# A change to a kernel

A Trainium2 kernel in Tile for eight cores. Each change is traced through the code before it is run; then its result is given, and at the end why.

## The inputs

From the reference program:

~~~python
D_MODEL = 1024
BATCH = 1
SEQ = 512
DEPTH = 2
HEAD_DIM = 64
N_HEADS = D_MODEL // HEAD_DIM
A_KV_HEADS = 4
CMP_BLOCK = 32
CMP_STRIDE = 16
CMP_HIDDEN = 256
SEL_BLOCK = 64
N_SELECT = 16
WINDOW_A = 512
QUERY_BLOCK = 128
B_KV_HEADS = 2
WINDOW_B = 128
N_A_LAYERS = max(1, DEPTH // 2)
D_FF = 2816
CONV_WIDTH = 3
ROPE_THETA = 10000.0
EPS = 1e-6
NEG = -1e30
FORCE = 1e6
A_SPLIT = [N_HEADS * HEAD_DIM] + [A_KV_HEADS * HEAD_DIM] * 6 + [3 * N_HEADS]
A_IN_COLS = sum(A_SPLIT)
kernel_name = 'hybrid_nsa_swa_sink_yoco_convffn'
_drawn_inputs = setup_float32
def setup_float32(seed: int = 0) -> dict:
    key = jax.random.key(0)
    ks = jax.random.split(key, 18)
    d = D_MODEL
    n_a = N_A_LAYERS
    n_b = DEPTH - N_A_LAYERS
    f32 = jnp.float32
    def w(k, shape, fan_in):
        return jax.random.normal(k, shape, f32) * (fan_in ** -0.5)
    def gain(k, shape):
        return 1.0 + 0.02 * jax.random.normal(k, shape, f32)
    return {
        'x': jax.random.normal(ks[0], (BATCH, SEQ, d), f32),
        'norm_attn': gain(ks[1], (DEPTH, d)),
        'norm_ffn': gain(ks[2], (DEPTH, d)),
        'a_w_in': w(ks[3], (n_a, d, A_IN_COLS), d),
        'a_cmp_pos': 0.1 * jax.random.normal(ks[4], (n_a, 2, CMP_BLOCK, HEAD_DIM), f32),
        'a_cmp_w1': w(ks[5], (n_a, 2, CMP_BLOCK * HEAD_DIM, CMP_HIDDEN), CMP_BLOCK * HEAD_DIM),
        'a_cmp_w2': w(ks[6], (n_a, 2, CMP_HIDDEN, HEAD_DIM), CMP_HIDDEN),
        'a_w_out': w(ks[7], (n_a, d, d), d),
        'kv_norm': gain(ks[8], (d,)),
        'b_w_kv': w(ks[9], (d, 2 * B_KV_HEADS * HEAD_DIM), d),
        'b_w_q': w(ks[10], (n_b, d, d), d),
        'b_sinks': jax.random.normal(ks[11], (n_b, N_HEADS), f32),
        'b_w_out': w(ks[12], (n_b, d, d), d),
        'ffn_w_in': w(ks[13], (DEPTH, d, 2 * D_FF), d),
        'ffn_conv_w': w(ks[14], (DEPTH, CONV_WIDTH, 2 * D_FF), CONV_WIDTH),
        'ffn_conv_b': 0.02 * jax.random.normal(ks[15], (DEPTH, 2 * D_FF), f32),
        'ffn_w_out': w(ks[16], (DEPTH, D_FF, d), D_FF),
        'final_norm': gain(ks[17], (d,)),
    }
def setup_float32(seed=0):
    import zlib
    import numpy as np
    out = dict(_drawn_inputs(seed))
    spreads = {}
    factors = {'norm_attn': 7.632,
     'norm_ffn': 2.674,
     'kv_norm': 8.0,
     'b_sinks': 31.344,
     'ffn_conv_b': 2.68,
     'final_norm': 8.248}
    for name, (base, spread) in spreads.items():
        noise = np.random.default_rng([zlib.crc32(name.encode()), seed]).standard_normal(out[name].shape)
        drawn = base * np.exp(spread * noise) if base else spread * noise
        out[name] = jnp.asarray(drawn.astype(out[name].dtype))
    for name, factor in factors.items():
        out[name] = (out[name] * factor).astype(out[name].dtype)
    return out
def setup_inputs():
    return {k: jnp.asarray(v).astype(jnp.bfloat16) for k, v in setup_float32(0).items()}
~~~

## The kernel

This version passes the check below.

~~~python
from contextlib import ExitStack
import numpy as np
import ml_dtypes
import concourse.bass as bass
from concourse import mybir
dt = mybir.dt
ALU = mybir.AluOpType
AF = mybir.ActivationFunctionType
AX = mybir.AxisListType
BF, F16, F32 = dt.bfloat16, dt.float16, dt.float32
P = 128
T = 4
NCH = 2
CT = T // NCH
TK = CT * 16
CW = CT * 128
G8 = [list(range(8))]
NEG = -1e30
EPS = 1e-6
MT = [(0, 128), (128, 128), (256, 96)]
def input_shard_spec():
    return {}
def _tables():
    half = 32
    inv = np.float32(10000.0) ** (-np.arange(half, dtype=np.float32) / np.float32(half))
    ang = np.arange(512, dtype=np.float32)[:, None] * inv[None, :]
    cos = np.cos(ang).astype(np.float32).reshape(4, 128, 32).transpose(1, 0, 2)
    sin = np.sin(ang).astype(np.float32).reshape(4, 128, 32).transpose(1, 0, 2)
    sins = np.concatenate([-sin, sin], axis=2)
    cang = (np.arange(32, dtype=np.float32) * 16 + 31)[:, None] * inv[None, :]
    ccos = np.zeros((128, 32), np.float32)
    csin = np.zeros((128, 64), np.float32)
    ccos[:32] = 0.5 * np.cos(cang)
    csin[:32, :32] = -0.5 * np.sin(cang)
    csin[:32, 32:] = 0.5 * np.sin(cang)
    row = (np.arange(128) >= 31).astype(np.float32)[:, None]
    ident = np.eye(128, dtype=np.float32)
    c32 = np.concatenate(
        [cos.reshape(128, 128), sins.reshape(128, 256), ccos, csin, row, ident], axis=1
    )
    q = np.arange(128)[:, None]
    k = np.arange(128)[None, :]
    prev = np.where(k > q, 0.0, NEG)
    cur = np.where(k <= q, 0.0, NEG)
    cm = np.zeros((128, 4, 32))
    for t in range(4):
        e = np.arange(32)[None, :] * 16 + 31
        cm[:, t, :] = np.where(e <= t * 128 + q, 0.0, NEG)
    bfm = np.concatenate([ident, prev, cur, cm.reshape(128, 128)], axis=1).astype(ml_dtypes.bfloat16)
    sel = (np.arange(128)[:, None] % 16 == np.arange(16)[None, :]).astype(np.float16)
    f16m = np.concatenate([ident.astype(np.float16), sel], axis=1)
    c16 = np.concatenate([bfm, f16m.view(ml_dtypes.bfloat16)], axis=1)
    return np.ascontiguousarray(c32), np.ascontiguousarray(c16)
def kernel(tc, ins, outs):
    nc = tc.nc
    V, S, PE, PO, SY = nc.vector, nc.scalar, nc.tensor, nc.gpsimd, nc.sync
    dbg = ins.get("_dbg", {})
    pid = SY.partition_id()
    grp = pid // 2
    grpB = pid // 4
    c32, c16 = _tables()
    c32d = nc.inline_tensor(c32, name="c32")
    c16d = nc.inline_tensor(c16, name="c16")
    with tc.sbuf_pool(name="w", bufs=1) as wp, tc.sbuf_pool(name="a", bufs=1) as ap_, \
            tc.sbuf_pool(name="r", bufs=3) as rp, \
            tc.psum_pool(name="mm", bufs=3) as pmm, tc.psum_pool(name="ps", bufs=3) as pss, \
            tc.psum_pool(name="po", bufs=2) as poo, ExitStack() as es_:
        early = ExitStack()
        ep = early.enter_context(tc.sbuf_pool(name="e", bufs=1))
        def et(shape, d, name):
            return ep.tile(shape, d, name=name)
        def wt(shape, d, name):
            return wp.tile(shape, d, name=name)
        def mm(shape, d=F32, name="mm"):
            return pmm.tile(shape, d, name="mmt", tag="mm")
        def ds(a, n):
            return bass.ds(a, n)
        xs = [et([P, 1024], BF, f"x{t}") for t in range(T)]
        x2 = ins["x"][0]
        wA = et([P, 8, 518], BF, "wA")
        wv3 = ins["a_w_in"][0].rearrange("(k p) c -> p k c", p=P)
        k16 = wt([P, c16.shape[1]], BF, "k16")
        gn = wt([48, P], BF, "gn")
        def ld_wa(i):
            base = [1536, 2048, 1024, 1280, 1792, 2304][i]
            SY.dma_start(out=wA[:, :, 128 + 64 * i:192 + 64 * i], in_=wv3[:, :, ds(grp * 64 + base, 64)])
        wmt = wt([P, 512], BF, "wmt")
        PO.memset(wmt[:], 0.0)
        S.dma_start(out=k16[:], in_=c16d[:, :])
        SY.dma_start(out=wA[:, :, 0:128], in_=wv3[:, :, ds(pid * 128, 128)])
        S.dma_start(out=gn[0:16, :], in_=ins["norm_attn"][:, :].rearrange("l (k p) -> (l k) p", p=P))
        ld_wa(0)
        S.dma_start(out=gn[16:32, :], in_=ins["norm_ffn"][:, :].rearrange("l (k p) -> (l k) p", p=P))
        ld_wa(1)
        S.dma_start(out=gn[32:40, :], in_=ins["kv_norm"][:].rearrange("(k p) -> k p", p=P))
        S.dma_start(out=gn[40:48, :], in_=ins["final_norm"][:].rearrange("(k p) -> k p", p=P))
        for t in range(T):
            SY.dma_start(out=xs[t][:], in_=x2[t * P:(t + 1) * P, :])
        k32 = wt([P, c32.shape[1]], F32, "k32")
        SY.dma_start(out=k32[:], in_=c32d[:, :])
        for i in range(2, 6):
            ld_wa(i)
        SY.dma_start(out=wA[:, :, 512:518], in_=wv3[:, :, ds(pid * 6 + 2560, 6)])
        w1 = et([P, 32, 256], BF, "w1")
        for a in range(2):
            SY.dma_start(out=w1[64 * a:64 * a + 64, :, :],
                         in_=ins["a_cmp_w1"][0, a].rearrange("(i d) h -> d i h", d=64))
        posn = wt([32, 2, 64], BF, "posn")
        SY.dma_start(out=posn[:], in_=ins["a_cmp_pos"][0].rearrange("a i d -> i a d"))
        w2 = wt([P, 2, 2, 64], BF, "w2")
        for a in range(2):
            SY.dma_start(out=w2[:, a, :, :], in_=ins["a_cmp_w2"][0, a].rearrange("(h p) d -> p h d", p=P))
        xo = [wt([TK, 1024], BF, f"xo{c}") for c in range(NCH)]
        for t in range(T):
            SY.dma_start(out=xo[t // CT][16 * (t % CT):16 * (t % CT) + 16, :], in_=x2[ds(pid * 16 + t * P, 16), :])
        wo = [wt([P, 8, 1024], BF, "wo0"), None]
        SY.dma_start(out=wo[0][:], in_=ins["a_w_out"][0].rearrange("(k p) c -> p k c", p=P))
        fin = [wt([P, 8, 704], BF, "fin0"), None]
        fout = [wt([P, 3, 1024], BF, "fout0"), None]
        cvn = wt([8, 704], BF, "cvn")
        def load_ffn(l):
            v = ins["ffn_w_in"][l].rearrange("(k p) c -> p k c", p=P)
            for s in range(2):
                SY.dma_start(out=fin[l][:, :, 352 * s:352 * s + 352], in_=v[:, :, ds(pid * 352 + 2816 * s, 352)])
            o = ins["ffn_w_out"][l]
            SY.dma_start(out=fout[l][:, 0:2, :], in_=o[ds(pid * 352, 256), :].rearrange("(k p) c -> p k c", p=P))
            SY.dma_start(out=fout[l][0:96, 2, :], in_=o[ds(pid * 352 + 256, 96), :])
        for l in range(2):
            for s in range(2):
                SY.dma_start(out=cvn[4 * l:4 * l + 3, 352 * s:352 * s + 352],
                             in_=ins["ffn_conv_w"][l][:, ds(pid * 352 + 2816 * s, 352)])
                SY.dma_start(out=cvn[4 * l + 3:4 * l + 4, 352 * s:352 * s + 352],
                             in_=ins["ffn_conv_b"][l:l + 1, ds(pid * 352 + 2816 * s, 352)])
        load_ffn(0)
        wB = wt([P, 8, 256], BF, "wB")
        SY.dma_start(out=wB[:, :, 0:128], in_=ins["b_w_q"][0].rearrange("(k p) c -> p k c", p=P)[:, :, ds(pid * 128, 128)])
        bkv = ins["b_w_kv"][:, :].rearrange("(k p) c -> p k c", p=P)
        for s in range(2):
            SY.dma_start(out=wB[:, :, 128 + 64 * s:192 + 64 * s], in_=bkv[:, :, ds(grpB * 64 + 128 * s, 64)])
        snk = wt([P, 2], BF, "snk")
        SY.dma_start(out=snk[:], in_=ins["b_sinks"][0, ds(pid * 2, 2)].partition_broadcast(P))
        identb = k16[:, 0:128]
        mprev = k16[:, 128:256]
        mcur = k16[:, 256:384]
        mband = k16[:, 128:384]
        def cmask(t):
            return k16[:, 384 + 32 * t:384 + 32 * t + 31]
        ident16 = k16[:, 512:640].bitcast(F16)
        sel = k16[:, 640:656].bitcast(F16)
        cos = k32[:, 0:128].rearrange("p (t d) -> p t d", t=4)
        sins = k32[:, 128:384].rearrange("p (t d) -> p t d", t=4)
        ccos = k32[:, 384:416]
        csin = k32[:, 416:480]
        rowv = k32[:, 480:481]
        identf = k32[:, 481:609]
        ones = wt([P, P], BF, "ones")
        V.memset(ones[:], 1.0 / 1024.0)
        gT = wt([P, 48], F32, "gT")
        pg = mm([P, 48], BF)
        PE.transpose(pg[:], gn[:], identb[0:48, 0:48])
        S.copy(gT[:], pg[:])
        cv = wt([P, 6, 8], F32, "cv")
        def conv_params():
            for s in range(2):
                for m, (o, n) in enumerate(MT):
                    pc = mm([P, 8], BF)
                    PE.transpose(pc[0:n, :], cvn[0:8, 352 * s + o:352 * s + o + n], identb[0:8, 0:8])
                    if s == 0:
                        S.copy(cv[0:n, m, :], pc[0:n, :])
                    else:
                        S.mul(cv[0:n, 3 + m, :], pc[0:n, :], 0.5)
        def g_ap(i, w):
            return gT[:, 8 * i:8 * i + 8].unsqueeze(2).to_broadcast([P, 8, w])
        def rsqrt(out, x, n):
            y = rp.tile([P, n], F32, name="rsy", tag=f"rsy{n}", bufs=2)
            a = rp.tile([P, n], F32, name="rsa", tag=f"rsa{n}", bufs=2)
            yi = y[:].bitcast(dt.int32)
            V.tensor_scalar(out=yi, in0=x.bitcast(dt.int32), scalar1=1, scalar2=None, op0=ALU.arith_shift_right)
            V.tensor_scalar(out=yi, in0=yi, scalar1=-1.0, scalar2=1597463007.0, op0=ALU.mult, op1=ALU.add)
            for i in range(2):
                V.tensor_tensor(out=a[:], in0=y[:], in1=y[:], op=ALU.mult)
                V.scalar_tensor_tensor(out=a[:], in0=a[:], scalar=-0.5, in1=x, op0=ALU.mult, op1=ALU.mult)
                V.scalar_tensor_tensor(out=out if i else y[:], in0=a[:], scalar=1.5, in1=y[:], op0=ALU.add, op1=ALU.mult)
        xT = [et([P, 8, P], BF, f"xT{t}") for t in range(T)]
        ssq = wt([P, T], F32, "ssq")
        rstd = wt([P, T], F32, "rstd")
        hrstd = wt([P, T], F32, "hrstd")
        junk = ep.tile([P, 1024], BF, name="junk", tag="junk", bufs=1)
        msq = wt([P, T], F32, "msq")
        whi = et([P, 8, 256], F16, "whi")
        wlo = et([P, 8, 256], F16, "wlo")
        wvv = et([P, 8, 262], F16, "wvv")
        for k in range(8):
            g = gT[:, k:k + 1]
            S.mul(whi[:, k, :], wA[:, k, 0:256], g)
            V.scalar_tensor_tensor(out=wlo[:, k, :], in0=wA[:, k, 0:256], scalar=g, in1=whi[:, k, :],
                                   op0=ALU.mult, op1=ALU.subtract)
        def x_t(t):
            pt = mm([P, 8, P], BF)
            for k in range(8):
                PE.transpose(pt[:, k, :], xs[t][:, k * P:(k + 1) * P], identb)
            V.tensor_copy(xT[t][:], pt[:])
            S.activation(junk[:], xs[t][:], AF.Square, accum_out=ssq[:, t:t + 1])
        for t in range(T):
            x_t(t)
        V.tensor_scalar(out=msq[:], in0=ssq[:], scalar1=1.0 / 1024.0, scalar2=EPS, op0=ALU.mult, op1=ALU.add)
        rsqrt(rstd[:], msq[:], T)
        V.tensor_scalar(out=hrstd[:], in0=rstd[:], scalar1=0.5, scalar2=None, op0=ALU.mult)
        for k in range(8):
            if k < 4:
                PO.tensor_scalar(out=wvv[:, k, :], in0=wA[:, k, 256:518], scalar1=gT[:, k:k + 1], scalar2=None, op0=ALU.mult)
            else:
                S.mul(wvv[:, k, :], wA[:, k, 256:518], gT[:, k:k + 1])
        cosr = et([P, T, 32], F32, "cosr")
        sinr = et([P, T, 64], F32, "sinr")
        qA = [wt([P, 2, P], F16, f"qA{t}") for t in range(T)]
        kT = wt([P, 4, 512], F16, "kT")
        vsb = [wt([P, 256], F16, f"vsb{t}") for t in range(T)]
        gates = [wt([P, 6], F32, f"gates{t}") for t in range(T)]
        kv = wt([P, 544], F16, "kv")
        pas = [None] * T
        def proj_qk(ts):
            for t in ts:
                pas[t] = pss.tile([P, 4, 2, 32], F32, name="pas", tag="s")
            for k in range(8):
                for w in (whi, wlo):
                    for t in ts:
                        PE.matmul(pas[t][:], xT[t][:, k, :], w[:, k, :], start=k == 0 and w is whi, stop=k == 7 and w is wlo)
        def rope_a(t):
            V.tensor_scalar(out=cosr[:, t, :], in0=cos[:, t, :], scalar1=rstd[:, t:t + 1], scalar2=None, op0=ALU.mult)
            V.tensor_scalar(out=sinr[:, t, :], in0=sins[:, t, :], scalar1=rstd[:, t:t + 1], scalar2=None, op0=ALU.mult)
            pa = pas[t]
            t1 = rp.tile([P, 4, 2, 32], F32, name="t1", tag="t1", bufs=2)
            t2 = rp.tile([P, 4, 2, 32], F32, name="t2", tag="t2", bufs=2)
            cb = cosr[:, t, :].unsqueeze(1).unsqueeze(1).to_broadcast([P, 4, 2, 32])
            V.tensor_tensor(out=t1[:], in0=pa[:], in1=cb, op=ALU.mult)
            for hf in range(2):
                V.tensor_tensor(out=t2[:, :, hf, :], in0=pa[:, :, 1 - hf, :],
                                in1=sinr[:, t, 32 * hf:32 * hf + 32].unsqueeze(1).to_broadcast([P, 4, 32]), op=ALU.mult)
            sm = ep.tile([P, 4, 64], F32, name="sm", tag="sm", bufs=2)
            V.tensor_tensor(out=sm[:], in0=t1[:].rearrange("p h s d -> p h (s d)"),
                            in1=t2[:].rearrange("p h s d -> p h (s d)"), op=ALU.add)
            qk = ep.tile([P, 12, 64], F16, name="qk", tag="qk", bufs=2)
            ksb = sm[:, 2:4, :].unsqueeze(2).to_broadcast([P, 2, 2, 64])
            khi = qk[:, 4:8, :].rearrange("p (b u) d -> p b u d", u=2)
            klo = qk[:, 8:12, :].rearrange("p (b u) d -> p b u d", u=2)
            S.copy(qk[:, 0:4:2, :], sm[:, 0:2, :])
            S.copy(khi, ksb)
            PO.tensor_tensor(out=qk[:, 1:4:2, :], in0=sm[:, 0:2, :], in1=qk[:, 0:4:2, :], op=ALU.subtract)
            for u in range(2):
                PO.tensor_tensor(out=klo[:, :, u, :], in0=sm[:, 2:4, :], in1=khi[:, :, u, :], op=ALU.subtract)
            pq = mm([P, 6, P], F16)
            for i in range(6):
                PE.transpose(pq[:, i, :], qk[:, 2 * i:2 * i + 2, :].rearrange("p a d -> p (a d)"), ident16)
            S.mul(qA[t][:], pq[:, 0:2, :], 0.125)
            V.tensor_copy(kT[:, :, t * P:(t + 1) * P], pq[:, 2:6, :])
        def proj_v(t):
            pv = mm([P, 262])
            for k in range(8):
                PE.matmul(pv[:], xT[t][:, k, :], wvv[:, k, :], start=k == 0, stop=k == 7)
            S.mul(vsb[t][:, 0:128], pv[:, 0:128], rstd[:, t:t + 1])
            S.mul(vsb[t][:, 128:256], pv[:, 128:256], rstd[:, t:t + 1])
            th = rp.tile([P, 6], F32, name="gth", tag="gth")
            S.activation(th[:], pv[:, 256:262], AF.Tanh, scale=hrstd[:, t:t + 1])
            V.tensor_scalar(out=gates[t][:], in0=th[:], scalar1=0.5, scalar2=0.5, op0=ALU.mult, op1=ALU.add)
            if t == 0:
                V.tensor_scalar(out=gates[t][:, 0:6:3], in0=gates[t][:, 0:6:3], scalar1=rowv, scalar2=None, op0=ALU.mult)
            pk = mm([P, P], F16)
            PE.transpose(pk[:], vsb[t][:, 0:128], ident16)
            V.tensor_copy(kv[:, t * P:(t + 1) * P], pk[:])
        proj_qk((0, 1))
        rope_a(0)
        rope_a(1)
        proj_qk((2, 3))
        for t in range(T):
            proj_v(t)
        rope_a(2)
        rope_a(3)
        hb = wt([P, 4], F32, "hb")
        z = wt([P, 4, 31], F32, "z")
        zz = wt([P, 4, 31], F32, "zz")
        hid = wt([P, 4, 31], F16, "hid")
        vcc = wt([31, 64], F16, "vcc")
        c1 = wt([31, 2, 32], F32, "c1")
        c2 = wt([31, 2, 32], F32, "c2")
        kcd = wt([31, 64], F32, "kcd")
        kcx = wt([31, 4, 64], F16, "kcx")
        kccT = wt([P, 2, 31], F16, "kccT")
        def compress():
            ppos = mm([P, 32], BF)
            PE.transpose(ppos[:], posn[:].rearrange("i a d -> i (a d)"), identb[0:32, 0:32])
            V.tensor_copy(kv[:, 512:544], ppos[:])
            phids = [mm([P, 2, 33]) for _ in range(2)]
            for hf in range(2):
                for i in range(32):
                    for a in range(2):
                        o = 64 * a
                        PE.matmul(phids[a][:, hf, :], w1[o:o + 64, i, hf * P:hf * P + P],
                                  kv[o:o + 64, i:i + 16 * 32 + 1:16], start=i == 0, stop=i == 31)
            for a in range(2):
                V.tensor_copy(hb[:, 2 * a:2 * a + 2], phids[a][:, :, 32])
                V.tensor_tensor(out=z[:, 2 * a:2 * a + 2, :], in0=phids[a][:, :, 0:31],
                                in1=hb[:, 2 * a:2 * a + 2].unsqueeze(2).to_broadcast([P, 2, 31]), op=ALU.add)
            V.tensor_tensor(out=zz[:], in0=z[:], in1=z[:], op=ALU.mult)
            V.tensor_scalar(out=zz[:], in0=zz[:], scalar1=0.044715, scalar2=1.0, op0=ALU.mult, op1=ALU.add)
            V.tensor_tensor(out=zz[:], in0=zz[:], in1=z[:], op=ALU.mult)
            S.activation(zz[:], zz[:], AF.Tanh, scale=0.7978845608028654)
            V.scalar_tensor_tensor(out=hid[:], in0=zz[:], scalar=1.0, in1=z[:], op0=ALU.add, op1=ALU.mult)
            pkc = mm([P, 2, 2, 32])
            for a in range(2):
                for hf in range(2):
                    PE.matmul(pkc[0:31, a, :, :], hid[:, 2 * a + hf, :], w2[:, a, hf, :], start=hf == 0, stop=hf == 1)
            S.mul(vcc[:], pkc[0:31, 1, :, :].rearrange("p s d -> p (s d)"), 0.5)
            V.tensor_tensor(out=c1[:], in0=pkc[0:31, 0, :, :], in1=ccos[0:31, :].unsqueeze(1).to_broadcast([31, 2, 32]), op=ALU.mult)
            for hf in range(2):
                V.tensor_tensor(out=c2[:, hf, :], in0=pkc[0:31, 0, 1 - hf, :], in1=csin[0:31, 32 * hf:32 * hf + 32], op=ALU.mult)
            V.tensor_tensor(out=kcd[:], in0=c1[:].rearrange("p s d -> p (s d)"), in1=c2[:].rearrange("p s d -> p (s d)"), op=ALU.add)
            kcb = kcd[:].unsqueeze(1).to_broadcast([31, 2, 64])
            V.tensor_copy(kcx[:, 0:2, :], kcb)
            V.tensor_tensor(out=kcx[:, 2:4, :], in0=kcb, in1=kcx[:, 0:2, :], op=ALU.subtract)
            pkt = mm([P, 2, 32], F16)
            for i in range(2):
                PE.transpose(pkt[:, i, 0:31], kcx[:, 2 * i:2 * i + 2, :].rearrange("p a d -> p (a d)"), ident16[0:31, 0:31])
            V.tensor_copy(kccT[:], pkt[:, :, 0:31])
            conv_params()
        gB = wt([P, 8, 256], F16, "gB")
        snf = wt([P, 2], F32, "snf")
        nsnk = wt([P, 2], F32, "nsnk")
        def scale_b():
            for k in range(8):
                PO.tensor_scalar(out=gB[:, k, 0:128], in0=wB[:, k, 0:128], scalar1=gT[:, 8 + k:9 + k], scalar2=None, op0=ALU.mult)
                PO.tensor_scalar(out=gB[:, k, 128:256], in0=wB[:, k, 128:256], scalar1=gT[:, 32 + k:33 + k], scalar2=None, op0=ALU.mult)
            PO.tensor_copy(snf[:], snk[:])
            PO.tensor_scalar(out=nsnk[:], in0=snk[:], scalar1=-1.0, scalar2=None, op0=ALU.mult)
        flip = [0]
        def evac(out, in_):
            flip[0] ^= 1
            if flip[0]:
                V.tensor_copy(out, in_)
            else:
                S.copy(out, in_)
        def pv_unit(po, units, vs):
            n = len(units)
            kn = units[0][2]
            pe_ = mm([P, 512], F16)
            for i, (E, o, kn) in enumerate(units):
                PE.transpose(pe_[0:kn, i * P:i * P + P], E[:, o:o + kn], ident16)
            es = rp.tile([P, 512], F16, name="es", tag="es", bufs=3)
            evac(es[0:kn, 0:n * P], pe_[0:kn, 0:n * P])
            for i, (dst, v, st, sp) in enumerate(vs):
                PE.matmul(dst, es[0:kn, i * P:i * P + P], v, start=st, stop=sp)
        osb = [[wt([P, 8, CT, 16], F16, f"osb{l}{c}") for c in range(NCH)] for l in range(2)]
        A = {}
        def scores_a(t):
            nk = (t + 1) * P
            den = rp.tile([P, 2, 3], F32, name="den", tag="den", bufs=4)
            nm = rp.tile([P, 2, 3], F32, name="nm", tag="nm", bufs=4)
            po = poo.tile([P, 2, 3, 64], F32, name="po", tag="po")
            A[t] = (den, nm, po, {})
            per = max(1, 512 // nk)
            units = [(h, br) for br in (1, 2) for h in range(2)]
            for g in range(0, 4, per):
                ps = pss.tile([P, 512], F32, name="psS", tag="s")
                us = units[g:g + per]
                for i, (h, br) in enumerate(us):
                    pp = ps[:, i * nk:(i + 1) * nk]
                    PE.matmul(pp, qA[t][:, h, :], kT[:, br - 1, 0:nk], start=True, stop=False)
                    PE.matmul(pp, qA[t][:, h, :], kT[:, br + 1, 0:nk], start=False, stop=False)
                    PE.matmul(ps[:, (i + 1) * nk - P:(i + 1) * nk], identb, mcur, start=False, stop=True)
                nmu = rp.tile([P, 4], F32, name="nmu", tag="nmu", bufs=6)
                V.tensor_reduce(out=nmu[:, 0:len(us)], in_=ps[:, 0:len(us) * nk].rearrange("p (u k) -> p u k", k=nk),
                                axis=AX.X, op=ALU.max, negate=True)
                for i, (h, br) in enumerate(us):
                    E = rp.tile([P, 512], F16, name="E", tag="E", bufs=8)
                    S.activation(E[:, 0:nk], ps[:, i * nk:(i + 1) * nk], AF.Exp, bias=nmu[:, i:i + 1], accum_out=den[:, h, br:br + 1])
                    A[t][3][h, br] = E
        def pv_a(t):
            den, nm, po, Es = A[t]
            for br in (1, 2):
                for h in range(2):
                    E = Es[h, br]
                    pv_unit(po, [(E, b * P, P) for b in range(t + 1)],
                            [(po[:, h, br, :], vsb[b][:, 64 * (br + 1):64 * (br + 2)], b == 0, b == t) for b in range(t + 1)])
        def cmp_a(t):
            den, nm, po, Es = A[t]
            ps = pss.tile([P, 2, 31], F32, name="psC", tag="s")
            for h in range(2):
                PE.matmul(ps[:, h, :], qA[t][:, h, :], kccT[:, 0, :], start=True, stop=False)
                PE.matmul(ps[:, h, :], qA[t][:, h, :], kccT[:, 1, :], start=False, stop=False)
                PE.matmul(ps[:, h, :], identb, cmask(t), start=False, stop=True)
            V.tensor_reduce(out=nm[:, 0:2, 0], in_=ps[:], axis=AX.X, op=ALU.max, negate=True)
            E = rp.tile([P, 2, 32], F16, name="Ec", tag="Ec", bufs=4)
            for h in range(2):
                S.activation(E[:, h, 0:31], ps[:, h, :], AF.Exp, bias=nm[:, h, 0:1], accum_out=den[:, h, 0:1])
            r = rp.tile([P, 2, 3], F32, name="r", tag="r")
            V.reciprocal(r[:], den[:])
            V.tensor_tensor(out=r[:], in0=r[:], in1=gates[t][:].rearrange("p (h b) -> p h b", b=3), op=ALU.mult)
            pv_unit(po, [(E[:, h, :], 0, 31) for h in range(2)], [(po[:, h, 0, :], vcc[:, :], True, True) for h in range(2)])
            o3 = rp.tile([P, 2, 3, 64], F32, name="o3", tag="o3", bufs=1)
            V.tensor_tensor(out=o3[:], in0=po[:], in1=r[:].unsqueeze(3).to_broadcast([P, 2, 3, 64]), op=ALU.mult)
            oa = rp.tile([P, 2, 64], F32, name="oa", tag="oa", bufs=2)
            V.tensor_tensor(out=oa[:], in0=o3[:, :, 0, :], in1=o3[:, :, 1, :], op=ALU.add)
            on = rp.tile([P, 2, 64], F16, name="on", tag="on", bufs=2)
            V.tensor_tensor(out=on[:], in0=oa[:], in1=o3[:, :, 2, :], op=ALU.add)
            o_t(0, t, on)
        def o_t(l, t, on):
            pt = mm([P, 8, 16], F16)
            PE.transpose(pt[:].rearrange("p s j -> p (s j)"), on[:].rearrange("p h d -> p (h d)"), ident16)
            S.copy(osb[l][t // CT][:, :, t % CT, :], pt[:])
        def exchange(dst, src, **kw):
            with tc.collective(replica_groups=G8, shared_outs=[dst], sems=1) as cc:
                inc = cc.remote_dma_broadcast_einops(dst, src, remote_sem=cc.sems[0], **kw)
                cc.wait_inc(cc.sems[0], inc, acquire=[dst])
        orv = [[wt([P, 8, TK], F16, f"orv{l}{c}") for c in range(NCH)] for l in range(2)]
        hsb = [wt([P, 8, TK], F32, f"hsb{c}") for c in range(NCH)]
        evy = [wt([P, 8, 8, CT, 16], F16, f"evy{c}") for c in range(NCH)]
        prv = [wt([P, CT, 1024], F16, f"prv{c}") for c in range(NCH)]
        def ex_o(l, c):
            exchange(orv[l][c][:], osb[l][c][:].rearrange("p s t j -> p s (t j)"), rearrange="R p S f -> S p R f")
        def ex_h(c, hn):
            exchange(evy[c][:].rearrange("p r k t j -> p r (k t j)"), hn[:].rearrange("p k f -> p (k f)"), repeat="R p f -> S p R f")
        def normed(hsrc, gi):
            sq = rp.tile([P, 8, TK], BF, name="sq", tag="sq", bufs=2)
            S.activation(sq[:], hsrc, AF.Square)
            pz = mm([P, TK])
            for k in range(8):
                PE.matmul(pz[:], ones[:], sq[:, k, :], start=k == 0, stop=k == 7)
            rs = rp.tile([P, TK], F32, name="rs", tag="rs", bufs=2)
            ms = rp.tile([P, TK], F32, name="ms", tag="ms", bufs=2)
            V.tensor_scalar(out=ms[:], in0=pz[:], scalar1=EPS, scalar2=None, op0=ALU.add)
            rsqrt(rs[:], ms[:], TK)
            hg = hsrc
            if gi is not None:
                hgt = rp.tile([P, 8, TK], F32, name="hg", tag="hg", bufs=2)
                V.tensor_tensor(out=hgt[:], in0=hsrc, in1=g_ap(gi, TK), op=ALU.mult)
                hg = hgt[:]
            return hg, rs[:].unsqueeze(1).to_broadcast([P, 8, TK])
        def norm_send(c, hsrc, gi):
            hg, rb = normed(hsrc, gi)
            hn = rp.tile([P, 8, TK], F16, name="hn", tag="hn", bufs=2)
            V.tensor_tensor(out=hn[:], in0=hg, in1=rb, op=ALU.mult)
            ex_h(c, hn)
        def out_proj(l, c):
            ph = mm([P, 8, TK])
            for d in range(8):
                for r_ in range(8):
                    PE.matmul(ph[:, d, :], wo[l][:, r_, d * P:(d + 1) * P], orv[l][c][:, r_, :],
                              start=r_ == 0, stop=l == 1 and r_ == 7)
                if l == 0:
                    PE.matmul(ph[:, d, :], xo[c][:, d * P:(d + 1) * P], identb[0:TK, 0:TK], start=False, stop=True)
            if l == 0:
                S.copy(hsb[c][:], ph[:])
            else:
                V.tensor_tensor(out=hsb[c][:], in0=ph[:], in1=hsb[c][:], op=ALU.add)
            norm_send(c, hsb[c][:], 2 + l)
        u16 = [wt([P, 514], F16, f"u{m}") for m in range(6)]
        for m in range(6):
            PO.memset(u16[m][:, 0:2], 0.0)
        ACTS = {}
        def ffn_in(l, c, ms=(0, 1, 2)):
            acts = ACTS.setdefault((l, c), [])
            for m in ms:
                o, n = MT[m]
                cc = []
                for s in range(2):
                    mi = 3 * s + m
                    pu = mm([P, CT, 8, 16])
                    for k in range(8):
                        PE.matmul(pu[0:n], fin[l][:, k, 352 * s + o:352 * s + o + n],
                                  evy[c][:, :, k, :, :].rearrange("p r t j -> p t r j"), start=k == 0, stop=k == 7)
                    pf = pu[0:n].rearrange("p t r j -> p (t r j)")
                    u = u16[mi]
                    S.copy(u[0:n, 2 + c * CW:2 + (c + 1) * CW], pf)
                    def cw(i):
                        return cv[0:n, mi, 4 * l + i:4 * l + i + 1]
                    t0 = rp.tile([P, CW], F32, name="t0", tag="t0", bufs=4)
                    S.activation(t0[0:n], pf, AF.Identity, bias=cw(3), scale=cw(2))
                    V.scalar_tensor_tensor(out=t0[0:n], in0=u[0:n, 1 + c * CW:1 + (c + 1) * CW], scalar=cw(1), in1=t0[0:n],
                                           op0=ALU.mult, op1=ALU.add)
                    co = rp.tile([P, CW], F16, name="co", tag="co", bufs=3)
                    V.scalar_tensor_tensor(out=co[0:n], in0=u[0:n, c * CW:(c + 1) * CW], scalar=cw(0), in1=t0[0:n],
                                           op0=ALU.mult, op1=ALU.add)
                    cc.append(co)
                th = rp.tile([P, CW], F16, name="th", tag="th", bufs=2)
                S.activation(th[0:n], cc[0][0:n], AF.Tanh, scale=0.5)
                sg = rp.tile([P, CW], F16, name="sg", tag="sg", bufs=2)
                V.scalar_tensor_tensor(out=sg[0:n], in0=th[0:n], scalar=1.0, in1=cc[0][0:n], op0=ALU.add, op1=ALU.mult)
                act = rp.tile([P, CW], F16, name=f"act{m}", tag=f"act{m}", bufs=2)
                V.tensor_tensor(out=act[0:n], in0=sg[0:n], in1=cc[1][0:n], op=ALU.mult)
                acts.append(act)
        def ffn_out(l, c):
            acts = ACTS[l, c]
            part = rp.tile([P, CT, 1024], F16, name="part", tag="part", bufs=2)
            for tt in range(CT):
                for hf in range(2):
                    pp = pss.tile([P, 512], F32, name="pp", tag="s")
                    for m, (o, n) in enumerate(MT):
                        PE.matmul(pp[:], acts[m][0:n, tt * P:(tt + 1) * P], fout[l][0:n, m, hf * 512:hf * 512 + 512],
                                  start=m == 0, stop=m == 2)
                    evac(part[:, tt, hf * 512:hf * 512 + 512], pp[:])
            exchange(prv[c][:], part[:], rearrange="R (S j) t d -> S (R j) t d")
        def reduce_h(c):
            ph = mm([P, 8, CT, 16])
            for d in range(8):
                for tt in range(CT):
                    PE.matmul(ph[:, d, tt, :], prv[c][:, tt, d * P:(d + 1) * P], sel, start=True, stop=True)
            V.tensor_tensor(out=hsb[c][:], in0=ph[:].rearrange("p k t j -> p k (t j)"), in1=hsb[c][:], op=ALU.add)
        qTB = [wt([P, P], F16, f"qTB{t}") for t in range(T)]
        kTB = wt([P, 512], F16, "kTB")
        vB = [wt([P, 64], F16, f"vB{t}") for t in range(T)]
        def proj_b(c):
            for tt in range(CT):
                t = c * CT + tt
                pb = mm([P, 4, 2, 32])
                ht = rp.tile([P, 8, 8, 16], F16, name="ht", tag="ht", bufs=2)
                V.tensor_copy(ht[:], evy[c][:, :, :, tt, :].rearrange("p r k j -> p k r j"))
                for k in range(8):
                    PE.matmul(pb[:], ht[:, k, :, :].rearrange("p r j -> p (r j)"), gB[:, k, :], start=k == 0, stop=k == 7)
                t1 = rp.tile([P, 4, 2, 32], F32, name="t1", tag="t1", bufs=2)
                t2 = rp.tile([P, 4, 2, 32], F32, name="t2", tag="t2", bufs=2)
                V.tensor_tensor(out=t1[:, 0:3], in0=pb[:, 0:3],
                                in1=cos[:, t, :].unsqueeze(1).unsqueeze(1).to_broadcast([P, 3, 2, 32]), op=ALU.mult)
                for hf in range(2):
                    V.tensor_tensor(out=t2[:, 0:3, hf, :], in0=pb[:, 0:3, 1 - hf, :],
                                    in1=sins[:, t, 32 * hf:32 * hf + 32].unsqueeze(1).to_broadcast([P, 3, 32]), op=ALU.mult)
                S.copy(vB[t][:], pb[:, 3, :, :].rearrange("p s d -> p (s d)"))
                qk = rp.tile([P, 4, 64], F16, name="qkB", tag="qkB")
                a1 = t1[:].rearrange("p h s d -> p h (s d)")
                a2 = t2[:].rearrange("p h s d -> p h (s d)")
                V.tensor_tensor(out=qk[:, 0:3, :], in0=a1[:, 0:3, :], in1=a2[:, 0:3, :], op=ALU.add)
                V.tensor_copy(qk[:, 3, :], qk[:, 2, :])
                pq = mm([P, 2, P], F16)
                for i in range(2):
                    PE.transpose(pq[:, i, :], qk[:, 2 * i:2 * i + 2, :].rearrange("p a d -> p (a d)"), ident16)
                S.mul(qTB[t][:], pq[:, 0, :], 0.125)
                V.tensor_copy(kTB[:, t * P:(t + 1) * P], pq[:, 1, :])
        def attn_b(t):
            den = rp.tile([P, 2], F32, name="denB", tag="denB")
            nm = rp.tile([P, 2], F32, name="nmB", tag="nmB")
            es = rp.tile([P, 2], F32, name="esB", tag="esB")
            blocks = [t - 1, t] if t else [0]
            n = len(blocks) * P
            pl, Es = [], []
            for h in range(2):
                hs = slice(64 * h, 64 * h + 64)
                ps = pss.tile([P, 512], F32, name="psS", tag="s")
                PE.matmul(ps[:, 0:n], qTB[t][hs, :], kTB[hs, blocks[0] * P:(t + 1) * P], start=True, stop=False)
                PE.matmul(ps[:, 0:n], identb, mband if t else mcur, start=False, stop=True)
                V.tensor_reduce(out=nm[:, h:h + 1], in_=ps[:, 0:n], axis=AX.X, op=ALU.max, negate=True)
                V.tensor_tensor(out=nm[:, h:h + 1], in0=nm[:, h:h + 1], in1=nsnk[:, h:h + 1], op=ALU.min)
                E = rp.tile([P, 512], F16, name="E", tag="E", bufs=8)
                S.activation(E[:, 0:n], ps[:, 0:n], AF.Exp, bias=nm[:, h:h + 1], accum_out=den[:, h:h + 1])
                S.activation(es[:, h:h + 1], snf[:, h:h + 1], AF.Exp, bias=nm[:, h:h + 1])
                Es.append(E)
            V.tensor_tensor(out=den[:], in0=den[:], in1=es[:], op=ALU.add)
            r = rp.tile([P, 2], F32, name="rB", tag="rB")
            V.reciprocal(r[:], den[:])
            po = poo.tile([P, 2, 64], F32, name="po", tag="po")
            nb = len(blocks)
            units = [(Es[h], i * P, P) for h in range(2) for i in range(nb)]
            pv_unit(po, units, [(po[:, h, :], vB[b][:], i == 0, i == nb - 1) for h in range(2) for i, b in enumerate(blocks)])
            on = rp.tile([P, 2, 64], F16, name="on", tag="on", bufs=2)
            V.tensor_tensor(out=on[:], in0=po[:], in1=r[:].unsqueeze(2).to_broadcast([P, 2, 64]), op=ALU.mult)
            o_t(1, t, on)
        def final(c):
            hg, rb = normed(hsb[c][:], 5)
            ho = rp.tile([P, 8, TK], F32, name="ho", tag="ho", bufs=2)
            V.tensor_tensor(out=ho[:], in0=hg, in1=rb, op=ALU.mult)
            fn = lp.tile([16, CT, 1024], BF, name="fn", tag="fn", bufs=2)
            for tt in range(CT):
                for hf in range(2):
                    pf = mm([16, 512])
                    for d in range(4):
                        PE.transpose(pf[:, d * P:(d + 1) * P], ho[:, 4 * hf + d, tt * 16:tt * 16 + 16], identf)
                    evac(fn[:, tt, hf * 512:hf * 512 + 512], pf[:])
            exchange(fo[c][:], fn[:], repeat="R j t d -> S (R j) t d")
            SY.dma_start(out=outs[0][0].rearrange("(t p) d -> p t d", p=P)[:, c * CT:(c + 1) * CT, :], in_=fo[c][:])
        early.close()
        lp = es_.enter_context(tc.sbuf_pool(name="l", bufs=1, reuse_waits="tile"))
        wo[1] = lp.tile([P, 8, 1024], BF, name="wo1")
        fin[1] = lp.tile([P, 8, 704], BF, name="fin1")
        fout[1] = lp.tile([P, 3, 1024], BF, name="fout1")
        fo = [lp.tile([P, CT, 1024], BF, name=f"fo{c}") for c in range(NCH)]
        def gate(dst, src):
            V.tensor_copy(dst, src)
        compress()
        scores_a(0)
        scores_a(1)
        pv_a(0)
        pv_a(1)
        cmp_a(0)
        cmp_a(1)
        ex_o(0, 0)
        scores_a(2)
        pv_a(2)
        out_proj(0, 0)
        cmp_a(2)
        scores_a(3)
        pv_a(3)
        cmp_a(3)
        ex_o(0, 1)
        ffn_in(0, 0, (0, 1))
        out_proj(0, 1)
        ffn_in(0, 0, (2,))
        ffn_out(0, 0)
        scale_b()
        gate(wo[1][:, 0, 0:1], evy[0][:, 0, 0, 0, 0:1])
        SY.dma_start(out=wo[1][:], in_=ins["b_w_out"][0].rearrange("(k p) c -> p k c", p=P))
        gate(fin[1][:, 0, 0:1], evy[1][:, 0, 0, 0, 0:1])
        gate(fin[1][:, 0, 352:353], evy[1][:, 0, 0, 0, 0:1])
        gate(fout[1][:, 0, 0:1], evy[1][:, 0, 0, 0, 0:1])
        gate(fout[1][:, 2, 0:1], evy[1][:, 0, 0, 0, 0:1])
        load_ffn(1)
        ffn_in(0, 1, (0, 1))
        reduce_h(0)
        norm_send(0, hsb[0][:], None)
        ffn_in(0, 1, (2,))
        ffn_out(0, 1)
        proj_b(0)
        attn_b(0)
        attn_b(1)
        reduce_h(1)
        norm_send(1, hsb[1][:], None)
        ex_o(1, 0)
        out_proj(1, 0)
        proj_b(1)
        attn_b(2)
        attn_b(3)
        ex_o(1, 1)
        ffn_in(1, 0, (0, 1))
        out_proj(1, 1)
        ffn_in(1, 0, (2,))
        ffn_out(1, 0)
        ffn_in(1, 1, (0, 1))
        reduce_h(0)
        ffn_in(1, 1, (2,))
        ffn_out(1, 1)
        final(0)
        reduce_h(1)
        final(1)
~~~

## The check

Each version is built for the chip and then run in the instruction-level simulator with its race detector on. The run must end, and the outputs must be finite and agree with the reference within bounds. A version can fail by a data race, a semaphore race, a deadlock, NaN or inf, wrong values, a read of memory that it has not written, or a refusal by the build. The simulator fills memory that was never written with NaN and refuses most reads of bytes that still belong to an earlier tile. Tile gives a tile its slot at its first write; tiles of one tag take their slots in the order in which the code first writes them, while other ready work may be reordered; a deadlock over slots is found when the kernel is built. The race detector takes semaphore waits and drains, with what follows from them, as order. Queue order serves between TensorE's matmuls and transposes, except in the row-tile case below; on another engine it does not order a compute instruction's write after an earlier compute instruction's read, whatever the distance. It also counts as data races, when nothing orders them, two engines on one PSUM bank and 32-partition quadrant, reads included; two matmuls from different row tiles of one tiling mode into one bank and quadrant; and two Pool instructions in which different Q7 cores both read or both write the same 16 partitions, the cores being counted from each operand's start partition. A wait on an engine's compute instruction covers its earlier compute instructions. Most reads of SBUF or PSUM bytes last written under another tensor's name are refused, padding included.

## Change 1, to the kernel above

~~~diff
--- before.py
+++ after.py
@@ -17,6 +17,7 @@
 G8 = [list(range(8))]
 NEG = -1e30
 EPS = 1e-6
+RS = 64.0 / 9.0
 MT = [(0, 128), (128, 128), (256, 96)]
 def input_shard_spec():
     return {}
@@ -64,7 +65,7 @@
     with tc.sbuf_pool(name="w", bufs=1) as wp, tc.sbuf_pool(name="a", bufs=1) as ap_, \
             tc.sbuf_pool(name="r", bufs=3) as rp, \
             tc.psum_pool(name="mm", bufs=3) as pmm, tc.psum_pool(name="ps", bufs=3) as pss, \
-            tc.psum_pool(name="po", bufs=2) as poo, ExitStack() as es_:
+            tc.psum_pool(name="po", bufs=1) as poo, ExitStack() as es_:
         early = ExitStack()
         ep = early.enter_context(tc.sbuf_pool(name="e", bufs=1))
         def et(shape, d, name):
@@ -85,7 +86,18 @@
             base = [1536, 2048, 1024, 1280, 1792, 2304][i]
             SY.dma_start(out=wA[:, :, 128 + 64 * i:192 + 64 * i], in_=wv3[:, :, ds(grp * 64 + base, 64)])
         wmt = wt([P, 512], BF, "wmt")
-        PO.memset(wmt[:], 0.0)
+        V.memset(wmt[:], 0.0)
+        pob = [poo.tile([P, 512], F32, name=f"pob{i}") for i in range(2)]
+        def warm(n, rhs=None):
+            for i in range(n):
+                r_ = wmt[:, 0:128] if rhs is None else rhs
+                PE.matmul(pob[0][:, 384:384 + r_.shape[-1]], wmt[:, 0:128], r_, start=True, stop=True)
+        pw = mm([P, 512])
+        for i in range(12):
+            PE.matmul(pw[:], wmt[:, 0:128], wmt[:], start=True, stop=True)
+        for k in range(8):
+            for i in range(2):
+                warm(1, wA[:, k, 0:128])
         S.dma_start(out=k16[:], in_=c16d[:, :])
         SY.dma_start(out=wA[:, :, 0:128], in_=wv3[:, :, ds(pid * 128, 128)])
         S.dma_start(out=gn[0:16, :], in_=ins["norm_attn"][:, :].rearrange("l (k p) -> (l k) p", p=P))
@@ -174,13 +186,12 @@
         def rsqrt(out, x, n):
             y = rp.tile([P, n], F32, name="rsy", tag=f"rsy{n}", bufs=2)
             a = rp.tile([P, n], F32, name="rsa", tag=f"rsa{n}", bufs=2)
-            yi = y[:].bitcast(dt.int32)
-            V.tensor_scalar(out=yi, in0=x.bitcast(dt.int32), scalar1=1, scalar2=None, op0=ALU.arith_shift_right)
-            V.tensor_scalar(out=yi, in0=yi, scalar1=-1.0, scalar2=1597463007.0, op0=ALU.mult, op1=ALU.add)
-            for i in range(2):
-                V.tensor_tensor(out=a[:], in0=y[:], in1=y[:], op=ALU.mult)
-                V.scalar_tensor_tensor(out=a[:], in0=a[:], scalar=-0.5, in1=x, op0=ALU.mult, op1=ALU.mult)
-                V.scalar_tensor_tensor(out=out if i else y[:], in0=a[:], scalar=1.5, in1=y[:], op0=ALU.add, op1=ALU.mult)
+            V.tensor_scalar(out=y[:].bitcast(dt.int32), in0=x.bitcast(dt.int32), scalar1=-0.5, scalar2=1597463007.0,
+                            op0=ALU.mult, op1=ALU.add)
+            V.tensor_tensor(out=a[:], in0=y[:], in1=y[:], op=ALU.mult)
+            V.tensor_tensor(out=a[:], in0=a[:], in1=x, op=ALU.mult)
+            V.scalar_tensor_tensor(out=a[:], in0=a[:], scalar=-10.0 / 3.0, in1=a[:], op0=ALU.add, op1=ALU.mult)
+            V.scalar_tensor_tensor(out=out, in0=a[:], scalar=5.0, in1=y[:], op0=ALU.add, op1=ALU.mult)
         xT = [et([P, 8, P], BF, f"xT{t}") for t in range(T)]
         ssq = wt([P, T], F32, "ssq")
         rstd = wt([P, T], F32, "rstd")
@@ -203,7 +214,7 @@
             S.activation(junk[:], xs[t][:], AF.Square, accum_out=ssq[:, t:t + 1])
         for t in range(T):
             x_t(t)
-        V.tensor_scalar(out=msq[:], in0=ssq[:], scalar1=1.0 / 1024.0, scalar2=EPS, op0=ALU.mult, op1=ALU.add)
+        V.tensor_scalar(out=msq[:], in0=ssq[:], scalar1=RS / 1024.0, scalar2=RS * EPS, op0=ALU.mult, op1=ALU.add)
         rsqrt(rstd[:], msq[:], T)
         V.tensor_scalar(out=hrstd[:], in0=rstd[:], scalar1=0.5, scalar2=None, op0=ALU.mult)
         for k in range(8):
@@ -355,7 +366,7 @@
             nk = (t + 1) * P
             den = rp.tile([P, 2, 3], F32, name="den", tag="den", bufs=4)
             nm = rp.tile([P, 2, 3], F32, name="nm", tag="nm", bufs=4)
-            po = poo.tile([P, 2, 3, 64], F32, name="po", tag="po")
+            po = pob[t % 2][:, 0:384].rearrange("p (h b d) -> p h b d", h=2, b=3)
             A[t] = (den, nm, po, {})
             per = max(1, 512 // nk)
             units = [(h, br) for br in (1, 2) for h in range(2)]
@@ -397,7 +408,7 @@
             V.tensor_tensor(out=r[:], in0=r[:], in1=gates[t][:].rearrange("p (h b) -> p h b", b=3), op=ALU.mult)
             pv_unit(po, [(E[:, h, :], 0, 31) for h in range(2)], [(po[:, h, 0, :], vcc[:, :], True, True) for h in range(2)])
             o3 = rp.tile([P, 2, 3, 64], F32, name="o3", tag="o3", bufs=1)
-            V.tensor_tensor(out=o3[:], in0=po[:], in1=r[:].unsqueeze(3).to_broadcast([P, 2, 3, 64]), op=ALU.mult)
+            V.tensor_tensor(out=o3[:], in0=po, in1=r[:].unsqueeze(3).to_broadcast([P, 2, 3, 64]), op=ALU.mult)
             oa = rp.tile([P, 2, 64], F32, name="oa", tag="oa", bufs=2)
             V.tensor_tensor(out=oa[:], in0=o3[:, :, 0, :], in1=o3[:, :, 1, :], op=ALU.add)
             on = rp.tile([P, 2, 64], F16, name="on", tag="on", bufs=2)
@@ -427,7 +438,7 @@
                 PE.matmul(pz[:], ones[:], sq[:, k, :], start=k == 0, stop=k == 7)
             rs = rp.tile([P, TK], F32, name="rs", tag="rs", bufs=2)
             ms = rp.tile([P, TK], F32, name="ms", tag="ms", bufs=2)
-            V.tensor_scalar(out=ms[:], in0=pz[:], scalar1=EPS, scalar2=None, op0=ALU.add)
+            V.tensor_scalar(out=ms[:], in0=pz[:], scalar1=EPS, scalar2=RS, op0=ALU.add, op1=ALU.mult)
             rsqrt(rs[:], ms[:], TK)
             hg = hsrc
             if gi is not None:
@@ -555,12 +566,12 @@
             V.tensor_tensor(out=den[:], in0=den[:], in1=es[:], op=ALU.add)
             r = rp.tile([P, 2], F32, name="rB", tag="rB")
             V.reciprocal(r[:], den[:])
-            po = poo.tile([P, 2, 64], F32, name="po", tag="po")
+            po = pob[t % 2][:, 0:128].rearrange("p (h d) -> p h d", h=2)
             nb = len(blocks)
             units = [(Es[h], i * P, P) for h in range(2) for i in range(nb)]
             pv_unit(po, units, [(po[:, h, :], vB[b][:], i == 0, i == nb - 1) for h in range(2) for i, b in enumerate(blocks)])
             on = rp.tile([P, 2, 64], F16, name="on", tag="on", bufs=2)
-            V.tensor_tensor(out=on[:], in0=po[:], in1=r[:].unsqueeze(2).to_broadcast([P, 2, 64]), op=ALU.mult)
+            V.tensor_tensor(out=on[:], in0=po, in1=r[:].unsqueeze(2).to_broadcast([P, 2, 64]), op=ALU.mult)
             o_t(1, t, on)
         def final(c):
             hg, rb = normed(hsb[c][:], 5)
~~~

### Trace

1. The hunks, in the diff's order.
 - `RS = 64.0 / 9.0`: a new Python constant.
 - `poo` goes from `bufs=2` to `bufs=1`.
 - `wmt` is set by `V.memset` instead of `PO.memset`. New tiles are `pob[0]` and `pob[1]` (PSUM, [128,512] fp32, one bank each) and `pw` (tag `mm`). Twelve matmuls go into `pw`, and sixteen `warm(1, wA[:, k, 0:128])` matmuls go into `pob[0][:, 384:512]`.
 - `rsqrt` is rewritten: one seed instruction and one higher-order step.
 - `msq` is scaled by `RS`, and so is `ms` in `normed`.
 - `scores_a` and `attn_b` take `po` as a view of `pob[t % 2]`. `cmp_a` and `attn_b` pass `in0=po`.

2. The `poo` pool. The old form used one tag `po` with two slots. The new form has names `pob0` and `pob1`, one slot each. Could the two names share a single slot and deadlock? `xs` is built the same way, with `f"x{t}"` in a `bufs=1` pool and no tag. Distinct names take distinct slots. PSUM then holds 3 + 3 + 2 = 8 banks, equal to the 8 banks of a partition. Closed.

3. `V.memset(wmt[:], 0.0)` writes 512 bf16 in SBUF, which is legal for VectorE. The twelve `pw` matmuls read `wmt[:, 0:128]` and `wmt[:]`, written just above under that name. The output is 512 fp32 = 2048 bytes, exactly one bank. Nobody reads `pw`. It takes one of three `mm` slots, and its last accessor is a matmul that waits on nothing later, so the slot is released. Closed.

4. The sixteen `warm` calls. The loop runs `for k in range(8): for i in range(2): warm(1, wA[:, k, 0:128])`.
 - First trip, k=0: `PE.matmul(pob[0][:, 384:512], wmt[:, 0:128], wA[:, 0, 0:128], start=True, stop=True)`. A middle trip with k=4 reads `wA[:, 4, 0:128]`, and the last reads `wA[:, 7, 0:128]`.
 - The output columns are 384 + 128 = 512, inside the bank. Both operands are bf16 in SBUF, and K=128.

 Who writes `wA` before these reads? Its creation is `wA = et([P, 8, 518], BF, "wA")`, which writes nothing.

5. The writers of `wA`, in program order.
 - `ld_wa` is defined above the new block, but a definition issues no DMA. Its calls `ld_wa(0)`, `ld_wa(1)` and the loop `for i in range(2, 6)` come later, and they write columns 128 to 511 only.
 - Columns 512:518 are written later still.
 - Columns 0:128 are written by one line only: `SY.dma_start(out=wA[:, :, 0:128], in_=wv3[:, :, ds(pid * 128, 128)])`. In the new file this stands after the `warm` loop and after `S.dma_start(out=k16[:], in_=c16d[:, :])`.

 Could Tile turn the pair round, so that the load lands first? Tile builds its dependencies from the order of accesses as traced. A matmul traced ahead of the DMA on the same bytes is a reader that the write must follow, not a reader that waits for the write. So the load is held behind the matmuls.

 When the first matmul reads `wA[:, 0, 0:128]`, these columns have had no write. Nothing of an earlier run of the kernel filled them. The read is of memory that was never written, on every schedule and on all eight cores.

6. Is the zero stationary operand a way out? `wmt` is all zero, and the result in `pob[0][:, 384:512]` is never read by `po`, which covers columns 0:384 or 0:128. That removes the effect on the outputs, yet the operand is still fetched. Zero times the NaN fill is NaN in PSUM, so a non-finite value would be the second symptom. The read comes before the product. This does not close the fault.

7. `po` in layer A. For t=0 and 2 it is `pob[0]`; for t=1 and 3, `pob[1]`. `scores_a(2)` issues no access to `po`. `pv_a(2)` writes `pob[0]` after `cmp_a(0)` has read it in program order, so Tile orders the write after the read. The groups in the bank, `po[:, h, br, :]`, are finished one at a time: in `pv_a` each starts with `b == 0` and ends with `b == t` before the next begins, and in `cmp_a` each is a single matmul. The Trainium skill's PSUM page says a first matmul clears written bits over the bank, not data, so the earlier finished columns keep their sums. Closed.

8. `po` in layer B. The view `pob[t % 2][:, 0:128]` has 2×64 columns, written by `pv_unit` and read by the `on` product. The same tile name is used throughout, so no foreign bytes are read. The unused columns are not read either. Closed.

9. `in0=po` and `po[:, h, br, :]`: `po` is now a rearranged access pattern. `h=2, b=3` gives d = 384/6 = 64, and `h=2` on 128 gives d = 64. The shapes match the broadcasts `[P, 2, 3, 64]` and `[P, 2, 64]`. Closed.

10. `rsqrt` by numbers. The input is x' = (64/9)x, so the seed is y ≈ (3/8)/√x. Then a = y²x' ≈ 1. The fourth instruction gives (a − 10/3)·a ≈ −7/3, and the last gives (−7/3 + 5)·y = (8/3)·(3/8)/√x = 1/√x.
 - With r = y√x', the output is proportional to r⁵ − (10/3)r³ + 5r, whose derivative is 5(r² − 1)². A seed error of 3.5 % therefore becomes about 20/3 · 0.035³ · 3/8, near 1e-4. That is below fp16 and bf16 rounding of what follows.
 - Folding the shift into `-0.5` works on the int32 value converted to fp32. The rounding of about 64 in the bit pattern is negligible against a seed error of percents.

 Closed.

11. The scale reaches both callers. `msq` uses `RS / 1024.0` and `RS * EPS`, giving RS·(mean + EPS). `ms` uses add `EPS` and then multiply by `RS`, giving the same. `pz` is the only PSUM input of that instruction. Closed.

12. Weighing. Steps 4 and 5 give a fault that is certain on every schedule and comes at the start of the kernel: sixteen matmuls use `wA[:, k, 0:128]` before its only writer. NaN in `pob[0]` would be its consequence and ranks second. Everything else closed. The forecast is a refused read of never-written memory.

Verdict before the run: it reads memory that it has not written, or goes out of bounds (chance of passing: 3 in 100).

### Result

The version read memory that it had not written, or went out of bounds.

~~~text
concourse.bass_interp.WorkerFailure: Worker process crashed during simulation: 1 (exit code 1), 2 (exit code 1), 3 (exit code 1), 4 (exit code 1), 5 (exit code 1), 6 (exit code 1), 7 (exit code 1)
Worker 1 raised RuntimeError: Attempt to read data for sbuf tensor wA_121 (id: 10) accessed memory that's uninitialized
(The other workers' errors are in this exception's `raised`, and on stderr.)
~~~

## Trying a fix

Steps 4 and 5 found it: the uninitialized sbuf tensor `wA_121` (id 10) that worker 1 reports is `wA`, read by the `warm` loop traced above its load. The loop has to follow the DMA into `wA[:, :, 0:128]`.

~~~diff
--- before.py
+++ after.py
@@ -96,9 +96,9 @@
         for i in range(12):
             PE.matmul(pw[:], wmt[:, 0:128], wmt[:], start=True, stop=True)
+        S.dma_start(out=k16[:], in_=c16d[:, :])
+        SY.dma_start(out=wA[:, :, 0:128], in_=wv3[:, :, ds(pid * 128, 128)])
         for k in range(8):
             for i in range(2):
                 warm(1, wA[:, k, 0:128])
-        S.dma_start(out=k16[:], in_=c16d[:, :])
-        SY.dma_start(out=wA[:, :, 0:128], in_=wv3[:, :, ds(pid * 128, 128)])
         S.dma_start(out=gn[0:16, :], in_=ins["norm_attn"][:, :].rearrange("l (k p) -> (l k) p", p=P))
         ld_wa(0)
~~~

The DMA writes columns 0:128 of all eight `k` blocks, so each of the sixteen matmuls now waits for written bytes. The later `ld_wa` calls write disjoint columns. The twelve `pw` matmuls read only the memset `wmt`. PSUM stays at 3 + 3 + 2 = 8 banks. What remains is a second fault hidden behind the first, chiefly in the new `rsqrt` or the `pob` views; both work out on paper. Chance of passing: 90 in 100.

The patched version passed the check.

The run confirms that the order was the fault; the patched version was not run on a chip. The patch cures it: the sixteen matmuls now wait for the bytes they read, and no wait beyond that is added. All that is given up is their start ahead of the load, which was the fault itself. No printed line reads another part of `wA` before its load. The new `rsqrt` and the `pob` views passed with the rest, not alone.

## Why change 1 failed

The deciding rule is the check's stated one, a refused read of unwritten memory, together with Tile's ordering by traced accesses: a read traced before the load gets no wait on it. Before the change the first reader of `wA` was `S.mul(whi[:, k, :], wA[:, k, 0:256], g)`, traced after the loads.

On a chip the matmuls would multiply stale SBUF bytes by the zero weights of `wmt`. Their result lands in `pob[0][:, 384:512]`, which no later line reads, and the first matmul of each later group overwrites its own columns. By the code the output would not change, so only the checker objects; not run on a chip.

The trace in hindsight. Steps 4 and 5 decided it, and they hold.

Step 7 rests on the order of the calls; they run `cmp_a(0)`, `cmp_a(1)`, `ex_o(0, 0)`, `scores_a(2)`, `pv_a(2)`, so it holds.

The patched version keeps `pob`, the zeroed `wmt` on VectorE, the new `rsqrt` and the `RS` scaling, so its pass supports steps 2, 3 and 7 to 11 in the simulator, taken together. Step 6's NaN in `pob[0]` would have been a consequence, not a separate fault; the run stopped at the read first.

To carry over. When a change adds or moves a read of a tile, on any engine, check that every byte it reads is written by some line traced earlier in the program, even if the result is discarded.
